# Splitting the RMS-norm scale broadcast into two generator steps, and moving attention's query loads and output stores to another DMA-issuing engine

A Trainium2 kernel in Tile, reviewed for correctness before it was run.

## The reference

~~~python
import math
import jax, jax.numpy as jnp
from jax import lax
import numpy as np
D_MODEL = 1024
BATCH = 1
SEQ = 1024
DEPTH = 2
GRID_W = 64
CTX_LEN = 256
N_HEADS = 4
HEAD_DIM = 64
V_DIM = 2 * HEAD_DIM
QK_WIDTH = N_HEADS * 2 * HEAD_DIM
ATTN_WIDTH = N_HEADS * V_DIM
SSM_WIDTH = D_MODEL // 4
SSM_P = 16
SSM_G = SSM_WIDTH // SSM_P
SSM_N = 64
FNET_WIDTH = D_MODEL // 4
FNET_G = 4
FNET_C = FNET_WIDTH // FNET_G
MIX_WIDTH = ATTN_WIDTH + SSM_WIDTH + FNET_WIDTH
IN_WIDTH = 2 * QK_WIDTH + ATTN_WIDTH + SSM_WIDTH + FNET_WIDTH
D_FF = 4 * D_MODEL
Q_BLOCK = 128
ROPE_BASE = 10000.0
EPS = 1e-6
kernel_name = 'hybrid_diffattn_s5_fnet_dit_block'
def rms_norm(x, g):
    xf = x.astype(jnp.float32)
    y = xf * lax.rsqrt(jnp.mean(xf * xf, axis=-1, keepdims=True) + EPS)
    return (y * g.astype(jnp.float32)).astype(x.dtype)
def axial_rope_tables(n_tokens):
    rows = n_tokens // GRID_W
    t = jnp.arange(rows * GRID_W)
    row = (t // GRID_W).astype(jnp.float32)
    col = (t % GRID_W).astype(jnp.float32)
    n_freq = HEAD_DIM // 4
    inv = jnp.power(ROPE_BASE, -jnp.arange(n_freq, dtype=jnp.float32) / n_freq)
    ang = jnp.concatenate([row[:, None] * inv, col[:, None] * inv], axis=-1)
    return jnp.cos(ang), jnp.sin(ang)
def apply_rope(x, cos, sin):
    half = x.shape[-1] // 2
    x1 = x[..., :half].astype(jnp.float32)
    x2 = x[..., half:].astype(jnp.float32)
    cos = cos[None, :, None, None, :]
    sin = sin[None, :, None, None, :]
    return jnp.concatenate([x1 * cos - x2 * sin, x2 * cos + x1 * sin], axis=-1).astype(x.dtype)
def diff_attention(q, k, v, lam):
    b, lq, h, _, dh = q.shape
    nb = lq // Q_BLOCK
    qb = jnp.moveaxis(q.reshape(b, nb, Q_BLOCK, h, 2, dh), 1, 0)
    scale = dh ** -0.5
    def one_block(qblk):
        s = jnp.einsum('bqhmd,bkhmd->bmhqk', qblk, k).astype(jnp.float32) * scale
        p = jax.nn.softmax(s, axis=-1)
        w = p[:, 0] - lam * p[:, 1]
        return jnp.einsum('bhqk,bkhd->bqhd', w.astype(v.dtype), v)
    out = lax.map(one_block, qb)
    return jnp.moveaxis(out, 0, 1).reshape(b, lq, h, v.shape[-1])
def zoh_discretise(a_re, a_im, log_dt, b_re, b_im):
    f32 = jnp.float32
    a_re = a_re.astype(f32)
    a_im = a_im.astype(f32)
    dt = jnp.exp(log_dt.astype(f32))[:, None]
    mag = jnp.exp(dt * a_re)
    ab_re = mag * jnp.cos(dt * a_im)
    ab_im = mag * jnp.sin(dt * a_im)
    den = a_re * a_re + a_im * a_im
    n_re = ab_re - 1.0
    f_re = (n_re * a_re + ab_im * a_im) / den
    f_im = (ab_im * a_re - n_re * a_im) / den
    b_re = b_re.astype(f32)
    b_im = b_im.astype(f32)
    bb_re = f_re[..., None] * b_re - f_im[..., None] * b_im
    bb_im = f_re[..., None] * b_im + f_im[..., None] * b_re
    return ab_re, ab_im, bb_re, bb_im
def _affine_combine(e1, e2):
    a1r, a1i, b1r, b1i = e1
    a2r, a2i, b2r, b2i = e2
    return (a2r * a1r - a2i * a1i,
            a2r * a1i + a2i * a1r,
            a2r * b1r - a2i * b1i + b2r,
            a2r * b1i + a2i * b1r + b2i)
def s5_scan(u, disc, s0, reverse):
    ab_re, ab_im, bb_re, bb_im = disc
    b, l, _ = u.shape
    uf = u.astype(jnp.float32).reshape(b, l, SSM_G, SSM_P)
    if reverse:
        uf = uf[:, ::-1]
    bu_re = jnp.einsum('blgp,gnp->blgn', uf, bb_re)
    bu_im = jnp.einsum('blgp,gnp->blgn', uf, bb_im)
    if s0 is not None:
        s0_re, s0_im = s0
        bu_re = bu_re.at[:, 0].add(ab_re * s0_re - ab_im * s0_im)
        bu_im = bu_im.at[:, 0].add(ab_re * s0_im + ab_im * s0_re)
    a_re = jnp.broadcast_to(ab_re, bu_re.shape)
    a_im = jnp.broadcast_to(ab_im, bu_im.shape)
    _, _, s_re, s_im = lax.associative_scan(_affine_combine, (a_re, a_im, bu_re, bu_im), axis=1)
    return s_re, s_im
def s5_readout(states, c_re, c_im, reverse):
    s_re, s_im = states
    y = (jnp.einsum('blgn,gpn->blgp', s_re, c_re.astype(jnp.float32))
         - jnp.einsum('blgn,gpn->blgp', s_im, c_im.astype(jnp.float32)))
    if reverse:
        y = y[:, ::-1]
    b, l = y.shape[:2]
    return y.reshape(b, l, SSM_WIDTH)
def s5_glu(y, p):
    h = jax.nn.gelu(y)
    return h * jax.nn.sigmoid(h @ p['w_glu'] + p['b_glu'])
def s5_mixer(u_x, u_c, p, ctx_out):
    d_skip = p['ssm_d'].astype(jnp.float32)
    y_x = d_skip * u_x.astype(jnp.float32)
    y_c = d_skip * u_c.astype(jnp.float32) if ctx_out else None
    for direction in range(2):
        rev = direction == 1
        disc = zoh_discretise(p['ssm_a_re'][direction], p['ssm_a_im'][direction],
                              p['ssm_log_dt'][direction], p['ssm_b_re'][direction],
                              p['ssm_b_im'][direction])
        st_c = s5_scan(u_c, disc, None, rev)
        st_x = s5_scan(u_x, disc, (st_c[0][:, -1], st_c[1][:, -1]), rev)
        y_x = y_x + s5_readout(st_x, p['ssm_c_re'][direction], p['ssm_c_im'][direction], rev)
        if ctx_out:
            y_c = y_c + s5_readout(st_c, p['ssm_c_re'][direction], p['ssm_c_im'][direction], rev)
    out_x = s5_glu(y_x.astype(u_x.dtype), p)
    out_c = s5_glu(y_c.astype(u_c.dtype), p) if ctx_out else None
    return out_x, out_c
def fourier_mix(h, w_fnet):
    b, l, _ = h.shape
    hf = h.astype(jnp.float32).reshape(b, l, FNET_G, FNET_C)
    z = jnp.fft.fftn(hf, axes=(1, 3), norm='ortho').real.astype(h.dtype)
    return jnp.einsum('blgc,gcd->blgd', z, w_fnet).reshape(b, l, FNET_WIDTH)
def sq_relu_mlp(h, p):
    return jnp.square(jax.nn.relu(h @ p['w_ff1'])) @ p['w_ff2']
def split_proj(proj):
    b, l, _ = proj.shape
    o1 = QK_WIDTH
    o2 = 2 * QK_WIDTH
    o3 = o2 + ATTN_WIDTH
    o4 = o3 + SSM_WIDTH
    q = proj[..., :o1].reshape(b, l, N_HEADS, 2, HEAD_DIM)
    k = proj[..., o1:o2].reshape(b, l, N_HEADS, 2, HEAD_DIM)
    v = proj[..., o2:o3].reshape(b, l, N_HEADS, V_DIM)
    return q, k, v, proj[..., o3:o4], proj[..., o4:]
def trunk_layer(x, ctx, c_act, cctx_act, rope, p, layer_idx, ctx_out):
    cos, sin = rope
    b, l, _ = x.shape
    bc, lc, _ = ctx.shape
    mod_x = (c_act @ p['w_mod'] + p['b_mod'])[:, None, :]
    mod_c = (cctx_act @ p['w_mod'] + p['b_mod'])[None, None, :]
    sh1x, sc1x, g1x, sh2x, sc2x, g2x = jnp.split(mod_x, 6, axis=-1)
    sh1c, sc1c, g1c, sh2c, sc2c, g2c = jnp.split(mod_c, 6, axis=-1)
    hx = rms_norm(x, p['g_norm1']) * (1.0 + sc1x) + sh1x
    hc = rms_norm(ctx, p['g_norm1']) * (1.0 + sc1c) + sh1c
    qx, kx, vx, ux, fx = split_proj(hx @ p['w_in'])
    qc, kc, vc, uc, fc = split_proj(hc @ p['w_in'])
    f32 = jnp.float32
    lam_init = 0.8 - 0.6 * math.exp(-0.3 * layer_idx)
    lam = (jnp.exp(jnp.sum(p['lam_q1'].astype(f32) * p['lam_k1'].astype(f32)))
           - jnp.exp(jnp.sum(p['lam_q2'].astype(f32) * p['lam_k2'].astype(f32))) + lam_init)
    qx = apply_rope(rms_norm(qx, p['g_qnorm']), cos, sin)
    kx = apply_rope(rms_norm(kx, p['g_knorm']), cos, sin)
    kc = rms_norm(kc, p['g_knorm'])
    k_all = jnp.concatenate([kc, kx], axis=1)
    v_all = jnp.concatenate([vc, vx], axis=1)
    ax = rms_norm(diff_attention(qx, k_all, v_all, lam), p['g_subln']) * (1.0 - lam_init)
    sx, sc = s5_mixer(ux, uc, p, ctx_out)
    mix_x = jnp.concatenate([ax.reshape(b, l, ATTN_WIDTH), sx, fourier_mix(fx, p['w_fnet'])], axis=-1)
    x = x + g1x * (mix_x @ p['w_out'])
    x = x + g2x * sq_relu_mlp(rms_norm(x, p['g_norm2']) * (1.0 + sc2x) + sh2x, p)
    if ctx_out:
        qc = rms_norm(qc, p['g_qnorm'])
        ac = rms_norm(diff_attention(qc, kc, vc, lam), p['g_subln']) * (1.0 - lam_init)
        mix_c = jnp.concatenate([ac.reshape(bc, lc, ATTN_WIDTH), sc, fourier_mix(fc, p['w_fnet'])], axis=-1)
        ctx = ctx + g1c * (mix_c @ p['w_out'])
        ctx = ctx + g2c * sq_relu_mlp(rms_norm(ctx, p['g_norm2']) * (1.0 + sc2c) + sh2c, p)
    return x, ctx
def setup_inputs(seed: int = 0) -> dict:
    key = jax.random.key(seed)
    ks = jax.random.split(key, 32)
    f32 = jnp.float32
    def nrm(k, shape, s):
        return jax.random.normal(k, shape, f32) * s
    n_idx = jnp.arange(SSM_N, dtype=f32)
    return {
        'x': nrm(ks[0], (BATCH, SEQ, D_MODEL), 1.0),
        'c': nrm(ks[1], (BATCH, D_MODEL), 1.0),
        'ctx': nrm(ks[2], (BATCH, CTX_LEN, D_MODEL), 1.0),
        'c_ctx': nrm(ks[3], (D_MODEL,), 1.0),
        'w_mod': nrm(ks[4], (DEPTH, D_MODEL, 6 * D_MODEL), 0.5 * D_MODEL ** -0.5),
        'b_mod': nrm(ks[5], (DEPTH, 6 * D_MODEL), 0.02),
        'g_norm1': 1.0 + nrm(ks[6], (DEPTH, D_MODEL), 0.02),
        'w_in': nrm(ks[7], (DEPTH, D_MODEL, IN_WIDTH), D_MODEL ** -0.5),
        'g_qnorm': 1.0 + nrm(ks[8], (DEPTH, HEAD_DIM), 0.02),
        'g_knorm': 1.0 + nrm(ks[9], (DEPTH, HEAD_DIM), 0.02),
        'lam_q1': nrm(ks[10], (DEPTH, HEAD_DIM), 0.1),
        'lam_k1': nrm(ks[11], (DEPTH, HEAD_DIM), 0.1),
        'lam_q2': nrm(ks[12], (DEPTH, HEAD_DIM), 0.1),
        'lam_k2': nrm(ks[13], (DEPTH, HEAD_DIM), 0.1),
        'g_subln': 1.0 + nrm(ks[14], (DEPTH, V_DIM), 0.02),
        'ssm_a_re': -0.5 + nrm(ks[15], (DEPTH, 2, SSM_G, SSM_N), 0.01),
        'ssm_a_im': jnp.pi * n_idx + nrm(ks[16], (DEPTH, 2, SSM_G, SSM_N), 0.01),
        'ssm_log_dt': jax.random.uniform(ks[17], (DEPTH, 2, SSM_G), f32,
                                         minval=math.log(1e-3), maxval=math.log(1e-1)),
        'ssm_b_re': nrm(ks[18], (DEPTH, 2, SSM_G, SSM_N, SSM_P), (2 * SSM_P) ** -0.5),
        'ssm_b_im': nrm(ks[19], (DEPTH, 2, SSM_G, SSM_N, SSM_P), (2 * SSM_P) ** -0.5),
        'ssm_c_re': nrm(ks[20], (DEPTH, 2, SSM_G, SSM_P, SSM_N), 0.5),
        'ssm_c_im': nrm(ks[21], (DEPTH, 2, SSM_G, SSM_P, SSM_N), 0.5),
        'ssm_d': nrm(ks[22], (DEPTH, SSM_WIDTH), 0.5),
        'w_glu': nrm(ks[23], (DEPTH, SSM_WIDTH, SSM_WIDTH), SSM_WIDTH ** -0.5),
        'b_glu': nrm(ks[24], (DEPTH, SSM_WIDTH), 0.02),
        'w_fnet': nrm(ks[25], (DEPTH, FNET_G, FNET_C, FNET_C), FNET_C ** -0.5),
        'w_out': nrm(ks[26], (DEPTH, MIX_WIDTH, D_MODEL), MIX_WIDTH ** -0.5),
        'g_norm2': 1.0 + nrm(ks[27], (DEPTH, D_MODEL), 0.02),
        'w_ff1': nrm(ks[28], (DEPTH, D_MODEL, D_FF), D_MODEL ** -0.5),
        'w_ff2': nrm(ks[29], (DEPTH, D_FF, D_MODEL), D_FF ** -0.5),
    }
def reference(x, c, ctx, c_ctx, w_mod, b_mod, g_norm1, w_in, g_qnorm, g_knorm,
              lam_q1, lam_k1, lam_q2, lam_k2, g_subln, ssm_a_re, ssm_a_im, ssm_log_dt,
              ssm_b_re, ssm_b_im, ssm_c_re, ssm_c_im, ssm_d, w_glu, b_glu, w_fnet,
              w_out, g_norm2, w_ff1, w_ff2):
    rope = axial_rope_tables(x.shape[1])
    c_act = jax.nn.silu(c)
    cctx_act = jax.nn.silu(c_ctx)
    for i in range(DEPTH):
        p = {
            'w_mod': w_mod[i], 'b_mod': b_mod[i], 'g_norm1': g_norm1[i], 'w_in': w_in[i],
            'g_qnorm': g_qnorm[i], 'g_knorm': g_knorm[i],
            'lam_q1': lam_q1[i], 'lam_k1': lam_k1[i], 'lam_q2': lam_q2[i], 'lam_k2': lam_k2[i],
            'g_subln': g_subln[i],
            'ssm_a_re': ssm_a_re[i], 'ssm_a_im': ssm_a_im[i], 'ssm_log_dt': ssm_log_dt[i],
            'ssm_b_re': ssm_b_re[i], 'ssm_b_im': ssm_b_im[i],
            'ssm_c_re': ssm_c_re[i], 'ssm_c_im': ssm_c_im[i], 'ssm_d': ssm_d[i],
            'w_glu': w_glu[i], 'b_glu': b_glu[i], 'w_fnet': w_fnet[i], 'w_out': w_out[i],
            'g_norm2': g_norm2[i], 'w_ff1': w_ff1[i], 'w_ff2': w_ff2[i],
        }
        x, ctx = trunk_layer(x, ctx, c_act, cctx_act, rope, p, i, i < DEPTH - 1)
    return x
_drawn_inputs = setup_inputs
def setup_inputs(seed=0):
    import zlib
    import numpy as np
    out = dict(_drawn_inputs(seed))
    spreads = {}
    factors = {'g_norm1': 8.0,
     'g_qnorm': 8.0,
     'g_knorm': 8.0,
     'lam_q1': 8.0,
     'lam_k1': 8.0,
     'lam_q2': 4.611,
     'lam_k2': 3.901,
     'g_subln': 8.0,
     'ssm_a_re': 8.0,
     'w_glu': 3.545,
     'b_glu': 8.0,
     'g_norm2': 4.57}
    for name, (base, spread) in spreads.items():
        noise = np.random.default_rng([zlib.crc32(name.encode()), seed]).standard_normal(out[name].shape)
        drawn = base * np.exp(spread * noise) if base else spread * noise
        out[name] = __import__('jax').numpy.asarray(drawn.astype(out[name].dtype))
    for name, factor in factors.items():
        out[name] = (out[name] * factor).astype(out[name].dtype)
    return out
~~~

## The kernel before

This version passed the check below.

Parts that the change does not touch are left out, as marked.

~~~python
import math
from itertools import chain
from contextlib import ExitStack, contextmanager, nullcontext
import numpy as np
import concourse.bacc as bacc
import concourse.bass as bass
import concourse.tile as tile
from concourse import mybir
from concourse.bass_utils import run_bass_kernel_spmd
from concourse.masks import make_identity
F32 = mybir.dt.float32
F32R = mybir.dt.float32r
BF16 = mybir.dt.bfloat16
I32 = mybir.dt.int32
AF = mybir.ActivationFunctionType
ALU = mybir.AluOpType
AX = mybir.AxisListType
DEPTH = 2
D = 1024
SEQ = 1024
CTX = 256
TOK = SEQ + CTX
NH = 4
DH = 64
SG = 16
SN = 64
SP = 16
NCH = TOK // 8
FF = 4096
EPS = 1e-6
KD = D // 128
GROUPS = ((0, 512), (512, 512), (1024, 256))
_INS = ('x', 'c', 'ctx', 'c_ctx', 'w_mod', 'b_mod', 'g_norm1', 'w_in', 'g_qnorm', 'g_knorm',
# ... lines 34 to 58 left out
class Block:
    def __init__(self, ctx, tc, io, out):
# ... lines 61 to 65 left out
        self.pools['pd'] = ctx.enter_context(tc.tile_pool(name='pd', bufs=1, space=bass.MemoryType.DRAM))
    @contextmanager
    def scope(self, psum=None, **bufs):
        old = dict(self.pools)
        with ExitStack() as ctx:
            for n, b in bufs.items():
                self.pools[n] = ctx.enter_context(self.tc.tile_pool(name=self.nm(n + '_'), bufs=b, reuse_waits='tile'))
            for n, b in (psum or {}).items():
                self.pools[n] = ctx.enter_context(self.tc.tile_pool(
# ... lines 75 to 82 left out
    def tl(self, pool, shape, dt=F32):
        return self.pools[pool].tile(list(shape), dt, tag=pool, name=self.nm(pool + '_t'))
# ... lines 85 to 98 left out
    def psmall(self, shape, tag, bufs, dt=F32):
        return self.pools['psm'].tile(list(shape), dt, tag=tag, name=self.nm(tag), bufs=bufs)
    def sm(self, cols, dt=F32):
        return self.psmall([128, 32], self.smtag, 5, dt)[:, 0:cols]
    def c1(self, shape, name, dt=F32):
        return self.pools['cst'].tile(list(shape), dt, tag=name, name=self.nm(name))
    def dram(self, shape, name):
        return self.pools['pd'].tile(list(shape), F32, tag=name, name=name)
# ... lines 107 to 132 left out
    def load_raw(self):
# ... lines 134 to 140 left out
        for j, n in enumerate(('ssm_a_re', 'ssm_a_im')):
            for l in range(2):
                small.append((ab[l * 16:l * 16 + 16, j].rearrange('g (d n) -> g d n', d=2), io[n][l].rearrange('d g n -> g d n')))
        for l in range(2):
            for d in range(2):
                small.append((scr[d * 64:d * 64 + 64, 2, l * 16:l * 16 + 16], io['ssm_log_dt'][l, d:d + 1].to_broadcast([64, 16])))
        small.append((rows[0:8], io['c'].rearrange('o (k p) -> (o k) p', p=128)))
        small.append((rows[8:16], io['c_ctx'].rearrange('(k p) -> k p', p=128)))
        o = 16
        for n, m in (('g_norm1', 16), ('g_norm2', 16), ('b_glu', 4)):
            small.append((rows[o:o + m], io[n].rearrange('l (k p) -> (l k) p', p=128)))
            o += m
        small.append((rows[52:54], io['g_subln']))
        small.append((bm, io['b_mod'].rearrange('l (k p) -> (l k) p', p=128)))
        xv = io['x'].rearrange('o (c i) d -> (o c) i d', i=8)
        cv = io['ctx'].rearrange('o (c i) d -> (o c) i d', i=8)
        raw = []
        for t in range(10):
# ... lines 159 to 161 left out
            else:
                for i4 in range(4):
                    dma(r[i4 * 32:i4 * 32 + 32], cv[:, t * 4 + i4 - 32])
            raw.append(r)
            for a, b in small[t * 2:t * 2 + 2]:
                dma(a, b)
        return raw, rows, bm, scr, ab
    def setup(self, rows, bm):
        nc, io = self.nc, self.io
        self.idn = self.c1([128, 128], 'idn')
        make_identity(nc, self.idn)
        self.ones = self.c1([128, 128], 'ones')
        nc.vector.memset(self.ones, 1.0)
        self.mhalf = self.c1([128, 16], 'mhalf')
        nc.vector.memset(self.mhalf, -0.5)
# ... lines 177 to 179 left out
        p = self.pb((128, 54))
        nc.tensor.transpose(p, rows[0:54], self.idn[0:54, 0:54])
        self.vc = self.c1([128, 54], 'vc')
        nc.vector.tensor_copy(self.vc, p)
# ... lines 184 to 190 left out
        p = self.pb((128, 96))
        nc.tensor.transpose(p, bm, self.idn[0:96, 0:96])
        self.bmod = self.c1([128, 2, 48], 'bmod')
        nc.vector.tensor_copy(self.bmod, p.rearrange('p (l k) -> p l k', l=2))
        self.mod = [self.c1([128, 48, 2], f'mod{l}') for l in range(DEPTH)]
        self.am = [[self.c1([128, KD, 2], f'am{l}{j}') for j in range(2)] for l in range(DEPTH)]
        self.XD = self.dram([KD, 128, TOK], 'XD')
        self.MD = self.dram([KD, 128, TOK], 'MD')
        self.QD = self.dram([10, 2, 128, 512], 'QD')
        self.KD = self.dram([NH, 2, 128, TOK], 'KD')
        self.UF = self.dram([TOK, 512], 'UF')
        self.HD = self.dram([SG, SP, 8, NCH], 'HD')
# ... lines 203 to 229 left out
        return [t[k // 2][:, k % 2] for k in range(KD)]
    def load_x(self, raws):
        nc, io = self.nc, self.io
        X = self.xtiles()
        ssq = self.c1([128, 10], 'ssq0')
        rb = []
        for g, (s, w) in enumerate(GROUPS):
            nt = w // 128
            raw = raws[g * 4:g * 4 + nt]
            for t, r in enumerate(raw):
                jk = self.tl('qk', [128, D], BF16)
                nc.scalar.activation(jk, r, AF.Square, accum_out=ssq[:, g * 4 + t:g * 4 + t + 1])
            for k in range(KD):
                p = self.pb()
                for t in range(nt):
                    nc.tensor.transpose(p[:, t * 128:(t + 1) * 128], raw[t][:, k * 128:(k + 1) * 128], self.idn)
                if k % 2:
                    nc.vector.tensor_copy(X[k][:, s:s + w], p[:, :w])
                else:
                    nc.scalar.copy(X[k][:, s:s + w], p[:, :w])
        ms, rs = self.sm(10), self.sm(10)
        nc.vector.tensor_scalar(ms, ssq, 1.0 / D, EPS, ALU.mult, ALU.add)
        self.rsqrt(ms, rs, 10)
        for g, (s, w) in enumerate(GROUPS):
            rb.append(self.norm_rb(rs[:, g * 4:], w))
        return X, rb
    def mod_apply(self, l, j0, nb, pv):
        nc = self.nc
        mod = self.mod[l][:, j0:j0 + nb, :]
        bs = self.bmod[:, l, j0:j0 + nb].unsqueeze(2).to_broadcast([128, nb, 2])
        nc.vector.tensor_tensor(mod, pv[:, :, 0:2], bs, ALU.add)
        if pv.shape[2] == 4:
            nc.vector.tensor_tensor(mod, pv[:, :, 2:4], mod, ALU.add)
        for m, gn in ((1, self.gn1), (4, self.gn2)):
            lo, hi = max(j0, m * 8), min(j0 + nb, m * 8 + 8)
            if lo < hi:
                nc.vector.scalar_tensor_tensor(self.am[l][m // 4][:, lo - m * 8:hi - m * 8], self.mod[l][:, lo:hi, :], 1.0,
                                               gn[:, l, lo - m * 8:hi - m * 8].unsqueeze(2).to_broadcast([128, hi - lo, 2]),
                                               ALU.add, ALU.mult)
    def mod_first(self, l):
        nc, io = self.nc, self.io
        W0 = []
        cs = self.c1([128, KD, 4], 'cs', F32R)
        cf = self.c1([128, KD, 4], 'cf')
        ca = self.cact.rearrange('p v k -> p k v')
        nc.vector.memset(cf, 0.0)
        nc.vector.tensor_copy(cf[:, :, 0:2], ca)
        nc.scalar.copy(cs[:, :, 0:2], ca)
        nc.vector.tensor_tensor(cs[:, :, 2:4], ca, cs[:, :, 0:2], ALU.subtract)
# ... lines 279 to 281 left out
        for b in range(2):
# ... lines 283 to 299 left out
            for j in range(2):
                o = self.tl('qk', (4, 512))
                (nc.scalar.copy, nc.vector.tensor_copy)[j](o, ps[j])
                for i in range(4):
                    nc.tensor.transpose(pt[:, j * 4 + i], o[:, i * 128:i * 128 + 128], self.idn[0:4, 0:4])
            self.mod_apply(l, b * 8, 8, pt)
        return W0
    def mod_rest(self, l, blocks, wt, at, dve, n=512, gate=False):
        nc, io = self.nc, self.io
        nb = n // 128
        def reduce(b, acc):
            if gate:
                r = self.sm(8).rearrange('p (i v) -> p i v', v=2)
                for v in range(2):
                    p = self.pf((128, 4, 128))
                    for i in range(nb):
                        nc.tensor.transpose(p[:, i], acc[v][:, i * 128:i * 128 + 128], self.idn)
                    nc.vector.reduce_sum(r[:, :, v], p, axis=AX.X)
                self.mod_apply(l, b * nb, nb, r)
                return
            p = self.pf((128, nb, 2))
            for i in range(nb):
                for v in range(2):
                    nc.tensor.matmul(p[:, i, v:v + 1], acc[v][:, i * 128:i * 128 + 128], self.ones[:, 0:1],
                                     start=(i + v == 0), stop=(i + v == nb), skip_group_check=True)
            self.mod_apply(l, b * nb, nb, p)
        prev = None
        for b in blocks:
            if n < 512 and prev is not None:
                reduce(*prev)
                prev = None
            acc = [at([128, n]) for _ in range(2)]
            for k in range(KD):
# ... lines 333 to 347 left out
                if k % 2 == 1:
                    yield
                if prev is not None and k == 3:
                    reduce(*prev)
                    prev = None
# ... lines 353 to 356 left out
    def mod_pe(self, l, blocks):
        nc, io = self.nc, self.io
        bursts = [(b, hf) for b in blocks for hf in range(2)]
        def load(i):
            b, hf = bursts[i]
            ws = []
            for q in range(4):
                w = self.tl('t2' if i % 2 else ('r2', 'r2', 'r2', 'mw')[q], [128, 512])
                nc.sync.dma_start(w, io['w_mod'][l, (hf * 4 + q) * 128:(hf * 4 + q + 1) * 128, b * 512:b * 512 + 512])
                ws.append(w)
            return ws
        nxt = load(0)
        yield
        for i, (b, hf) in enumerate(bursts):
            ws = nxt
            if i + 1 < len(bursts):
                nxt = load(i + 1)
            if hf == 0:
                p = self.pb()
            for q in range(4):
                nc.tensor.matmul(p[q * 32:q * 32 + 32], self.cw[:, hf * 4 + q], ws[q], start=(hf == 0), stop=(hf == 1),
                                 skip_group_check=True)
            yield
            if hf:
                o = self.bg((128, 512))
                nc.scalar.copy(o, p)
                pt = self.pb((128, 4, 4, 32))
                for j in range(4):
                    nc.tensor.transpose(pt[:, j].rearrange('p q v -> p (q v)'), o[:, j * 128:j * 128 + 128], self.idn)
                r = self.sm(8).rearrange('p (j v) -> p j v', v=2)
                nc.vector.reduce_sum(r, pt[:, :, :, 0:2].rearrange('p j q v -> p j v q'), axis=AX.X)
                self.mod_apply(l, b * 4, 4, r)
                yield
    def norm_rb(self, rs, w):
        nc = self.nc
        dg = self.t2()
        for t in range(w // 128):
            nc.vector.tensor_scalar(dg[:, t * 128:(t + 1) * 128], self.idn, rs[:, t:t + 1], None, ALU.mult)
        rb = self.pb()
        nc.tensor.matmul(rb[:, :w], self.ones, dg[:, :w], start=True, stop=True)
        return rb
    def norm_stats(self, X, s, w):
        nc = self.nc
        nt = w // 128
        acc = []
        for k in range(KD):
            q = self.tl('acc' if k == 1 else 't2', (128, 512))
            nc.scalar.activation(q[:, :w], X[k][:, s:s + w], AF.Square)
            if k < 2:
                acc.append(q)
            else:
                a, eng = (acc[1], nc.gpsimd) if k in (3, 5) else (acc[0], nc.vector)
                eng.tensor_tensor(a[:, :w], a[:, :w], q[:, :w], ALU.add)
                if k == KD - 1:
                    nc.vector.tensor_tensor(acc[0][:, :w], acc[0][:, :w], acc[1][:, :w], ALU.add)
            yield
        ps = self.pb((128, nt))
        for t in range(nt):
            nc.tensor.matmul(ps[:, t:t + 1], acc[0][:, t * 128:(t + 1) * 128], self.ones[:, 0:1],
                             start=(t == 0), stop=(t == nt - 1), skip_group_check=True)
        ms, rs = self.sm(nt), self.sm(nt)
        nc.vector.tensor_scalar(ms, ps, 1.0 / D, EPS, ALU.mult, ALU.add)
        self.rsqrt(ms, rs, nt)
        yield
        yield self.norm_rb(rs, w)
    def norm(self, X, H, L, s, w, A, B):
        for rb in self.norm_stats(X, s, w):
            yield
        self.norm_apply(X, H, L, s, w, rb[:, :w], A, B)
        yield
    def norm_apply(self, X, H, L, s, w, rb, A, B, shared=True):
        nc = self.nc
        v = 0 if s < SEQ else 1
        for k in range(KD):
            t = self.t2()
            nc.vector.scalar_tensor_tensor(t[:, :w], X[k][:, s:s + w], A[:, k, v:v + 1], rb, ALU.mult, ALU.mult)
            nc.scalar.activation(H[k][:, s:s + w], t[:, :w], AF.Identity, bias=B[:, k, v:v + 1])
            if shared and k in (1, 4):
                nc.scalar.activation(t[:, :w], t[:, :w], AF.Identity, bias=B[:, k, v:v + 1])
                nc.gpsimd.tensor_tensor(L[k][:, s:s + w], t[:, :w], H[k][:, s:s + w], ALU.subtract)
            else:
                nc.vector.scalar_tensor_tensor(L[k][:, s:s + w], t[:, :w], B[:, k, v:v + 1], H[k][:, s:s + w],
                                               ALU.add, ALU.subtract)
    def norm1(self, X, rb, between):
        with self.tc.high_priority():
            W0 = self.mod_first(0)
            H, L = self.pairs()
            chunks = ((0, 256), (256, 256), (512, 512), (1024, 256))
            for s, w in chunks[:1]:
                self.norm_apply(X, H, L, s, w, rb[0][:, s:s + w], self.am[0][0], self.mod[0][:, 0:8, :], False)
        for s, w in chunks[1:]:
            o = s % 512
            self.norm_apply(X, H, L, s, w, rb[s // 512][:, o:o + w], self.am[0][0], self.mod[0][:, 0:8, :], False)
            if s == 256:
                for _ in between:
# ... lines 452 to 459 left out
    def rope_tables(self, l):
# ... lines 461 to 465 left out
        for j, n in enumerate(('g_qnorm', 'g_knorm')):
            g = self.c1([128, 64], f'g{j}')
            nc.sync.dma_start(g, io[n][l:l + 1, :].to_broadcast([128, 64]))
            if j == 0:
                nc.vector.tensor_scalar(g, g, DH ** -0.5, None, ALU.mult)
            self.gq.append(g)
            gs = self.c1([128, 64], 'gs')
            nc.vector.tensor_scalar(gs[:, 0:32], g[:, 32:64], -1.0, None, ALU.mult)
            nc.vector.tensor_copy(gs[:, 32:64], g[:, 0:32])
            tb = self.tl('rt', [128, 2, 8, 64])
            for h, (a, w) in enumerate(((cs, g), (sn, gs))):
                w = w.rearrange('p (s d) -> p s d', s=2).unsqueeze(1).to_broadcast([128, 8, 2, 32])
                nc.vector.tensor_tensor(tb[:, h].rearrange('p t (s d) -> p t s d', s=2), a, w, ALU.mult)
            self.rope.append(tb)
    def qk_post(self, p, j, t, dst):
        nc = self.nc
        v = nc.vector
# ... lines 483 to 485 left out
        nc.scalar.activation(sq, p, AF.Square)
        ss, rs = self.sm(8), self.sm(8)
        v.reduce_sum(ss, sq, axis=AX.X)
        v.tensor_scalar(ss, ss, 1.0 / DH, EPS, ALU.mult, ALU.add)
        self.rsqrt(ss, rs, 8)
        if t < 8:
            tc, ts = (self.rope[j][:, h, t].unsqueeze(1).to_broadcast([128, 8, 64]) for h in range(2))
            v.tensor_tensor(dst, n, tc, ALU.mult)
            halves = [x.rearrange('p h (s d) -> p h s d', s=2) for x in (sq, n, ts)]
            v.tensor_tensor(halves[0], halves[1][:, :, ::-1], halves[2], ALU.mult)
            v.tensor_tensor(dst, dst, sq, ALU.add)
        else:
            v.tensor_tensor(dst, n, self.gq[j].unsqueeze(1).to_broadcast([128, 8, 64]), ALU.mult)
        v.tensor_tensor(dst, dst, rs.unsqueeze(2).to_broadcast([128, 8, 64]), ALU.mult)
    def stack(self, dst, x):
        nc = self.nc
        p = self.pb((128, 4, 128))
        for h in range(NH):
            nc.tensor.transpose(p[:, h], x[:, 2 * h:2 * h + 2].rearrange('p m d -> p (m d)'), self.idn)
        st = [self.t2((128, 4, 128), F32R) for _ in range(2)]
        self.split(p, *st)
        for e in range(2):
            nc.sync.dma_start(dst[e], st[e].bitcast(F32))
    def in_weights(self, l, j, ks=range(KD), eng=None):
        W = []
        for k in ks:
# ... lines 512 to 514 left out
            self.split(r, w[:, 0], w[:, 1], eng)
            W.append(w)
        return W
    def in_proj(self, l, H, L, V, W0, pre):
# ... lines 519 to 521 left out
        for j in (3, 1, 0):
            W = W0 if j == 3 else self.in_weights(l, j)
            for t in range(10):
                if last and t >= 8 and j == 0:
                    continue
                if j == 3 and t and pre is not None:
                    next(pre, None)
                cols = 256 if (last and t >= 8 and j == 3) else 512
# ... lines 530 to 536 left out
                if j < 2:
                    q = self.tl('qk', (128, 8, 64))
                    self.qk_post(p.rearrange('p (h d) -> p h d', h=8), j, t, q)
                    late.append(([self.KD[:, e, :, ts].rearrange('h p c -> p h c') if j else
                                  self.QD[t, e].rearrange('p (h c) -> p h c', h=NH) for e in range(2)], q))
                else:
                    f = self.t2()
# ... lines 544 to 553 left out
        W = self.in_weights(l, 2)
        for half in range(2):
            for t in range(10):
# ... lines 557 to 563 left out
                if half == 0:
                    if t % 5 == 0:
                        V.append(self.tl('kv', [128, 5, 512]))
                    nc.scalar.copy(V[t // 5][:, t % 5], p)
                else:
                    v = V[t // 5][:, t % 5]
                    nc.vector.tensor_tensor(v, v, p, ALU.add)
                if t % 2 and late:
                    self.stack(*late.pop(0))
                if t % 2:
                    yield
    def attention(self, l, V):
        nc = self.nc
        ST = []
        def load_k(h):
            ST.append([self.s5([128, TOK], F32R) for _ in range(2)])
            for m in range(2):
                for e in range(2):
                    nc.sync.dma_start(ST[h][m][e * 64:e * 64 + 64].bitcast(F32), self.KD[h, e, m * 64:m * 64 + 64])
        def load_q(t, pool='qs'):
            QS = [self.tl(pool, [128, 2, 4, 128], F32R) for _ in range(2)]
            for e in range(2):
                src = self.QD[t, e].rearrange('(m d) c -> d m c', m=2)
                for r in range(2):
                    dst = QS[e][r * 64:r * 64 + 64].rearrange('p m h c -> p m (h c)')
                    nc.sync.dma_start(dst.bitcast(F32), src)
            return QS
        def scores(h, t, QS, n):
            full = t < 8
            def product(dst, m, a, b):
                for e in range(2):
                    nc.tensor.matmul(dst, QS[e][:, m, h], ST[h][m][:, a:b], start=(e == 0), stop=(e == 1))
            C = self.pb((128, 2, CTX))
            for m in range(2):
                product(C[:, m], m, SEQ, TOK)
            mx = self.psmall([128, 2, 2], 'mx', 4)
            sm = self.psmall([128, 2, 2], 'es', 5)
            nc.vector.tensor_reduce(mx[:, :, 0], C, AX.X, ALU.max, negate=True)
            PR = [E[m][n % 4] for m in range(2)]
            for m in range(2):
                if full:
                    S = self.tl('s', [128, SEQ])
                    for a in (0, 512):
                        product(S[:, a:a + 512], m, a, a + 512)
                    nc.vector.tensor_reduce(mx[:, m, 1:2], S, AX.X, ALU.max, negate=True)
                    nc.vector.tensor_tensor(mx[:, m, 0:1], mx[:, m, 0:1], mx[:, m, 1:2], ALU.min)
                    nc.scalar.activation(PR[m][:, 0:SEQ], S, AF.Exp, bias=mx[:, m, 0:1], accum_out=sm[:, m, 1:2])
                nc.scalar.activation(PR[m][:, SEQ:TOK], C[:, m], AF.Exp, bias=mx[:, m, 0:1], accum_out=sm[:, m, 0:1])
            if full:
                nc.vector.tensor_tensor(sm[:, :, 0], sm[:, :, 0], sm[:, :, 1], ALU.add)
# ... lines 614 to 625 left out
        def values(h, t, PR, r0, AX4, ssq, n):
            WT = WTS[n % 2]
            full = t < 8
            po = self.pb((128, 384))
            o = po[:, 256:384]
            for s, w in ((SEQ, CTX), (0, 512), (512, 512))[:3 if full else 1]:
                p = po[:, 0:256] if s == SEQ else self.pb()
                for c in range(0, w, 128):
                    nc.tensor.transpose(p[:, c:c + 128], PR[:, s + c:s + c + 128], self.idn)
                nc.scalar.copy(WT[:, s:s + w], p[:, :w])
            ks = (8, 9, 0, 1, 2, 3, 4, 5, 6, 7)[:10 if full else 2]
            for c, kt in enumerate(ks):
                nc.tensor.matmul(o, WT[:, kt * 128:(kt + 1) * 128], V[kt // 5][:, kt % 5, h * 128:(h + 1) * 128],
                                 start=(c == 0), stop=(c == len(ks) - 1))
            nc.vector.tensor_scalar(AX4[:, h], o, r0, None, ALU.mult)
            jk = self.tl('jk', [128, 128])
            nc.scalar.activation(jk, AX4[:, h], AF.Square, accum_out=ssq[:, h:h + 1])
            if h == NH - 1:
                ms, rs = self.sm(4), self.sm(4)
                nc.vector.tensor_scalar(ms, ssq, 1.0 / 128, EPS, ALU.mult, ALU.add)
                self.rsqrt(ms, rs, 4)
                nc.gpsimd.tensor_tensor(AX4, AX4, rs.unsqueeze(2).to_broadcast([128, NH, 128]), ALU.mult)
        def finish(t, AX4, pool='ot'):
            p = self.pb((128, 4, 128))
            for a in range(NH):
                nc.tensor.transpose(p[:, a], AX4[:, a], self.idn)
            OT = self.tl(pool, [128, 4, 128])
            nc.scalar.activation(OT, p, AF.Copy, scale=self.gsub[:, l:l + 1])
            nc.sync.dma_start(self.MD[0:NH, :, t * 128:(t + 1) * 128].rearrange('h p c -> p h c'), OT)
        pend, done = [], []
        load_k(0)
        order = range(8) if l == DEPTH - 1 else (0, 1, 2, 8, 3, 4, 9, 5, 6, 7)
        nxt = load_q(0, 'w4')
        for h in range(1, NH):
            load_k(h)
        E = [[self.s5([128, TOK]) for _ in range(4)] for _ in range(2)]
        ww = self.tl('kv', [128, 2, TOK])
        WTS = [ww[:, i] for i in range(2)]
        for i, t in enumerate(order):
            QS = nxt
            if i + 1 < len(order):
                nxt = load_q(order[i + 1])
            AX4 = self.tl('ax' if i + 1 < len(order) else 't2', [128, 4, 128])
            ssq = self.psmall([128, 4], 'ssq', 3)
            for h in range(NH):
                old = pend.pop(0) if len(pend) > 2 else None
                if old is not None:
                    w = combine(*old[:4])
                pend.append((h, t, *scores(h, t, QS, i * NH + h), AX4, ssq, i * NH + h))
                if old is not None:
                    values(*old[:2], *w, *old[4:])
                if h == 2 and len(done) > 1:
                    finish(*done.pop(0))
                yield
            done.append((t, AX4))
        for old in pend:
            values(*old[:2], *combine(*old[:4]), *old[4:])
# ... lines 683 to 685 left out
    def ssm_setup(self, scr, raw):
        nc, io = self.nc, self.io
        v = nc.vector
        N = 32
        ar, ai, dt = (scr[:, i] for i in range(3))
        p = self.pf((128, 2, N))
        for j in range(2):
            nc.tensor.transpose(p[:, j], raw[:, j], self.idn[0:32, 0:32])
        v.tensor_copy(ar, p[:, 0])
        v.tensor_copy(ai, p[:, 1])
# ... lines 696 to 720 left out
        PW = self.bg([128, 9, 2, N])
# ... lines 722 to 726 left out
        for a in (1, 2, 4):
            tm = [pw[:, i, 0:a] for i in range(4)]
            src = PW[:, 1:1 + a]
            mul = [PW[:, a, j].unsqueeze(1).to_broadcast([128, a, N]) for j in range(2)]
            dst = PW[:, 1 + a:1 + 2 * a]
            self.cmul(e, (dst[:, :, 0], dst[:, :, 1]), (src[:, :, 0], src[:, :, 1]), mul, tm)
        den, nr, t0, t1 = (scr[:, 7 + i] for i in range(4))
        ab = (PW[:, 1, 0], PW[:, 1, 1])
# ... lines 735 to 749 left out
        for l in range(2):
            ls = slice(l * 16, l * 16 + 16)
            PT = self.bg([128, 2, 8, 2, SG])
# ... lines 753 to 757 left out
        WT = self.tl('pt', [128, 26, 2, N])
# ... lines 759 to 763 left out
        for i, o, n, k in ((0, 2, 2, 1), (0, 4, 4, 2), (0, 8, 4, 3), (4, 12, 4, 3), (16, 18, 2, 5), (16, 20, 4, 6), (16, 24, 2, 7)):
            tm = [pw[:, j, 0:n] for j in range(4)]
            mul = [cs[:, j, k + 1].unsqueeze(1).to_broadcast([128, n, N]) for j in range(2)]
            src, dst = WT[:, i:i + n], WT[:, o:o + n]
            self.cmul(e, (dst[:, :, 0], dst[:, :, 1]), (src[:, :, 0], src[:, :, 1]), mul, tm)
        for l in range(2):
            for b in (0, 4):
                WS = self.tl('pu', [128, 4, 52, 2])
                nc.scalar.copy(WS, WT[:, :, :, l * 16 + b * 2:l * 16 + b * 2 + 8].rearrange('p k j (b g) -> p b (k j) g', g=2))
                nc.sync.dma_start(self.WD[l][b:b + 4].rearrange('b p k j g -> p b (k j g)'), WS.rearrange('p b k g -> p b (k g)'))
    def ssm_weights(self, l, dma):
        nc, io = self.nc, self.io
        v = nc.vector
        if l == 0:
            r = self.bg((32, 16))
            dma.dma_start(r, io['ssm_d'].rearrange('l (g p) -> (l g) p', p=16))
            p = self.pf((16, 32))
            nc.tensor.transpose(p, r, self.idn[0:32, 0:32])
            self.Dd = self.c1([16, 32], 's_d')
            v.tensor_copy(self.Dd, p)
# ... lines 784 to 789 left out
        BB = self.bg([128, 2, SG, SP])
# ... lines 791 to 793 left out
        CC = self.bg([128, 2, SG, SP])
        for j, n in enumerate(('ssm_c_re', 'ssm_c_im')):
            for b in range(2):
                r = self.bg((128, 2, 64))
                dma.dma_start(r, io[n][l, :, b * 8:b * 8 + 8].rearrange('d g p n -> (g p) d n'))
                p = self.pf((128, 128))
                nc.tensor.transpose(p, r.rearrange('p d n -> p (d n)'), self.idn)
                nc.scalar.copy(CC[:, j, b * 8:b * 8 + 8].rearrange('p g q -> p (g q)'), p)
        dma.dma_start(self.BD[l][:, 1], CC)
    def ssm_params(self, l, eng, eng2):
        nc = self.nc
        PT = self.tl('pt', [128, 2, 8, 2, SG])
# ... lines 806 to 808 left out
        def products(b):
            gs = slice(b * 2, b * 2 + 2)
            sh = [128, 2, 8, SP]
            BW = self.tl('bw', [128, 264])
            BC = BW[:, 0:160].rearrange('p (e g q) -> p e g q', e=5, g=2)
            WT = BW[:, 160:264].rearrange('p (k j g) -> p j g k', k=26, j=2)
# ... lines 815 to 821 left out
            BV = self.bg([128, 2, 2, 128])
            R = self.bg([128, 2, 2, 128])
            oo = ([BV[:, j] for j in range(2)], [R[:, :, j] for j in range(2)])
            for h, (a, c, dst) in enumerate(((pv, bb, oo[0]), (pr, cc, oo[1]))):
                o = [d.rearrange('p g (i q) -> p g i q', q=SP) for d in dst]
                for i, op in enumerate((ALU.subtract, ALU.add)):
                    en = nc.vector if l == 0 and h == 1 and b % 2 == 0 else eng
# ... lines 829 to 834 left out
        def kernels(b, BC, WT, BV, R):
            g0 = b * 2
            VT = self.tl(small, [128, 2, 2, 128])
            p = self.pf((128, 2, 2, 128))
            for g in range(2):
                for j in range(2):
                    nc.tensor.transpose(p[:, g, j], BV[:, j, g], self.idn)
            nc.scalar.copy(VT, p)
            KF = self.tl(small, [16, 2, 15 * SP])
# ... lines 844 to 854 left out
            for g in range(2):
                nc.vector.scalar_tensor_tensor(KF[:, g, 112:128], self.idn[0:16, 0:16],
                                               self.Dd[:, l * 16 + g0 + g:l * 16 + g0 + g + 1],
                                               KF[:, g, 112:128], ALU.mult, ALU.add)
# ... lines 859 to 861 left out
        def twists(b, BC, WT, BV, R):
            TB = self.tl(small, [128, 2, 2, NCH])
# ... lines 864 to 884 left out
        for b in range(9):
            cur = products(b) if b < 8 else None
            if prev is not None:
                kernels(b - 1, *prev)
                twists(b - 1, *prev)
            prev = cur
            yield
    def ssm(self, l):
# ... lines 893 to 896 left out
        HH = work[:, 0]
        ut = self.tl('kv', [128, 2560])
        U = ut[:, 0:2048].rearrange('c (j f) -> c j f', j=8)
# ... lines 900 to 904 left out
        def load(b):
            PA = self.tl('pa', [128, 2, 5, 128])
# ... lines 907 to 912 left out
            CS = self.bg([128, 2, 2, NCH])
            nc.sync.dma_start(CS, self.CD[l][b])
            return PA, CS
        def states(b, PA, CS):
# ... lines 917 to 919 left out
            UC = x1(2, 32)[:, :, 0:128]
            UM = ut[:, 2048:2304].rearrange('c (g f) -> c g f', g=2)
            for dst, src in ((UC, uc), (UM, U[:, :, g0 * 16:g0 * 16 + 32])):
                for g in range(2):
                    nc.scalar.copy(dst[:, g].rearrange('c (j q) -> c j q', j=8), src[:, :, g * 16:g * 16 + 16])
            p = self.pf((128, 2, NCH))
            for g in range(2):
                nc.tensor.transpose(p[:, g, 0:32], UC[:, g], self.idn[0:32, 0:32])
                nc.tensor.transpose(p[:, g, 32:160], UM[:, g], self.idn)
            UT = x1(b % 2)
            nc.scalar.copy(UT, p)
            VS = self.bg([128, 2, 2, NCH])
            for g in range(2):
                p = self.pf((128, 2, NCH))
                for j in range(2):
                    nc.tensor.matmul(p[:, j], PA[:, g, 1 + j], UT[:, g], start=True, stop=True)
                nc.scalar.copy(VS[0:64, :, g], p[0:64])
                nc.scalar.copy(VS[64:128, :, g, 0:32], p[64:128, :, 0:32][:, :, ::-1])
# ... lines 938 to 951 left out
            S = VS
# ... lines 953 to 963 left out
        def readout(b, PA, UT, S):
            g0 = b * 2
            y = self.pf((128, 2, NCH))
            for g in range(2):
                nc.tensor.matmul(y[:, g, c0:], PA[:, g, 0], UT[:, g, c0:], start=True, stop=False)
                nc.tensor.matmul(y[:, g, c0:], PA[:, g, 3], S[:, 0, g, c0:], start=False, stop=False)
                nc.tensor.matmul(y[:, g, c0:], PA[:, g, 4], S[:, 1, g, c0:], start=False, stop=True)
            yv = y[:, :, c0:]
            sq, y4 = (x1(2 + i)[:, :, c0:] for i in range(2))
# ... lines 973 to 984 left out
        for b in range(9):
            cur = (b, states(b, *nxt)) if b < 8 else None
            yield
            if prev is not None:
                readout(prev[0], *prev[1])
            if b < 7:
# ... lines 991 to 994 left out
    def glu(self, l):
# ... lines 996 to 1004 left out
        for o in range(2):
            for (s, w) in GROUPS[:2 if last else 3]:
# ... lines 1007 to 1013 left out
                nc.vector.scalar_tensor_tensor(th, th, 1.0, hv[o], ALU.add, ALU.mult)
                nc.sync.dma_start(self.MD[4 + o][:, s:s + w], th.rearrange('p a b -> p (a b)'))
            yield
    def fnet(self, l):
# ... lines 1018 to 1027 left out
        for hf in range(2):
            for s in range(2):
                nc.tensor.matmul(p[:, hf, s], d64[:, s], wb[:, hf], start=True, stop=True)
        BD = self.tl('fb', [128, 2, 256])
        nc.vector.tensor_copy(BD.rearrange('p h c -> p (h c)'), p.rearrange('p h s c -> p (h s c)'))
        MM = self.tl('kv', [128, 2, TOK])
        M = [MM[:, b] for b in range(2)]
# ... lines 1035 to 1050 left out
        for hf in range(2):
            X = [self.bg([128, 512]) for _ in range(2)]
            for e in range(2):
                nc.scalar.copy(X[e], ps[hf][e])
            P, Q = self.pf((128, 2, 256)), self.pf((128, 2, 256))
            for e in range(2):
                nc.tensor.matmul(P[:, e], BD[:, hf, 0:128], X[e][:, 0:256], start=True, stop=True)
            for e in range(2):
                nc.tensor.matmul(Q[:, e], BD[:, hf, 128:256], X[e][:, 256:512], start=True, stop=True)
            nc.tensor.matmul(Q[:, 0, 0:1], BD[:, hf, 0:128], X[0][:, 256:257], start=True, stop=True, skip_group_check=True)
            pc = self.bg([128, 2, 256])
            nc.scalar.copy(pc, P)
            dst = M[hf][:, 0:SEQ].rearrange('c (i e p) -> c e p i', i=4, e=2)
            pv, qv = (a.rearrange('c e (p i) -> c e p i', i=4) for a in (pc, Q))
            for e in range(2):
                v.tensor_tensor(dst[:, e, 0:64], pv[:, e], qv[:, e], ALU.add)
            v.tensor_tensor(dst[:, 1, 64:128], pv[:, 1, ::-1, ::-1], qv[:, 1, ::-1, ::-1], ALU.subtract)
            v.tensor_tensor(dst[:, 0, 64:128, 1:4], pv[:, 0, ::-1, 3:0:-1], qv[:, 0, ::-1, 3:0:-1], ALU.subtract)
            v.tensor_tensor(dst[:, 0, 65:128, 0], pv[:, 0, 63:0:-1, 0], qv[:, 0, 63:0:-1, 0], ALU.subtract)
            nc.scalar.copy(M[hf][:, 0:1], pc[:, 0, 0:1])
            nc.scalar.copy(M[hf][:, 64:65], Q[:, 0, 0:1])
            yield
        if not last:
# ... lines 1074 to 1077 left out
            for hf in range(2):
# ... lines 1079 to 1081 left out
                X = self.bg([128, 512])
# ... lines 1083 to 1090 left out
        for hf in range(2):
            nc.sync.dma_start(self.MD[6 + hf][:, 0:n], M[hf][:, 0:n])
    def out_proj(self, l, fill):
        nc, io = self.nc, self.io
        groups = GROUPS if l < DEPTH - 1 else ((0, 512), (512, 256), (768, 256))
        X = self.xtiles()
        H, L = self.pairs()
        wo = io['w_out'][l].rearrange('(k p) c -> p k c', p=128)
        def mix(g):
            s, w = groups[g]
            for k in range(KD):
                r = self.r2()
                nc.sync.dma_start(r[:, :w], self.MD[k][:, s:s + w])
                self.split(r[:, :w], H[k][:, s:s + w], L[k][:, s:s + w])
        def weights(c):
            W = [self.tl('w4' if c < 4 else 'wo', [128, KD, 128], F32R) for _ in range(2)]
# ... lines 1107 to 1111 left out
        W = {0: weights(0)}
# ... lines 1113 to 1139 left out
    def ffn(self, l, X, H, L, pre, fill, tail):
# ... lines 1141 to 1145 left out
        def up(f):
            W = [self.w4([128, KD, 128], F32R) for _ in range(2)]
# ... lines 1148 to 1164 left out
        def down(f):
            W = [self.w4([128, D], F32R) for _ in range(2)]
# ... lines 1167 to 1286 left out
    def run(self):
        W0 = [None] * DEPTH
        tail = None
        for l in range(DEPTH):
            with self.dense(4, bg=7, qk=3, rope=1, rt=2):
# ... lines 1292 to 1306 left out
                V = []
# ... lines 1308 to 1329 left out
def kernel(**inputs):
# ... lines 1331 to 1334 left out
    io = {n: nc.dram_tensor(f'in_{n}_dram', list(a.shape), F32, kind='ExternalInput').ap() for n, a in arrays.items()}
    shape = list(arrays['x'].shape)
    out = nc.dram_tensor('out_0_dram', shape, F32, kind='ExternalOutput').ap()
# ... lines 1338 to 1344 left out
~~~

## The change

The norm's broadcast of 1/rms is split. `norm_dg` builds the scaled diagonal on the Vector engine, and one generator step later `norm_rb` multiplies it by ones on the Tensor engine. The matmul then finds its operand ready, and the PSUM tile is consumed at once instead of being held across a yield. In attention, the query loads and the stores of finished heads are issued from the Scalar engine's queue, which takes load off the sync queue.

~~~diff
--- before.py
+++ after.py
@@ -250,9 +250,9 @@
         ms, rs = self.sm(10), self.sm(10)
         nc.vector.tensor_scalar(ms, ssq, 1.0 / D, EPS, ALU.mult, ALU.add)
         self.rsqrt(ms, rs, 10)
         for g, (s, w) in enumerate(GROUPS):
-            rb.append(self.norm_rb(rs[:, g * 4:], w))
+            rb.append(self.norm_rb(self.norm_dg(rs[:, g * 4:], w), w))
         return X, rb
     def mod_apply(self, l, j0, nb, pv):
         nc = self.nc
         mod = self.mod[l][:, j0:j0 + nb, :]
@@ -386,15 +386,16 @@
                 r = self.sm(8).rearrange('p (j v) -> p j v', v=2)
                 nc.vector.reduce_sum(r, pt[:, :, :, 0:2].rearrange('p j q v -> p j v q'), axis=AX.X)
                 self.mod_apply(l, b * 4, 4, r)
                 yield
-    def norm_rb(self, rs, w):
-        nc = self.nc
+    def norm_dg(self, rs, w):
         dg = self.t2()
         for t in range(w // 128):
-            nc.vector.tensor_scalar(dg[:, t * 128:(t + 1) * 128], self.idn, rs[:, t:t + 1], None, ALU.mult)
+            self.nc.vector.tensor_scalar(dg[:, t * 128:(t + 1) * 128], self.idn, rs[:, t:t + 1], None, ALU.mult)
+        return dg
+    def norm_rb(self, dg, w):
         rb = self.pb()
-        nc.tensor.matmul(rb[:, :w], self.ones, dg[:, :w], start=True, stop=True)
+        self.nc.tensor.matmul(rb[:, :w], self.ones, dg[:, :w], start=True, stop=True)
         return rb
     def norm_stats(self, X, s, w):
         nc = self.nc
         nt = w // 128
@@ -417,12 +418,16 @@
         ms, rs = self.sm(nt), self.sm(nt)
         nc.vector.tensor_scalar(ms, ps, 1.0 / D, EPS, ALU.mult, ALU.add)
         self.rsqrt(ms, rs, nt)
         yield
-        yield self.norm_rb(rs, w)
+        dg = self.norm_dg(rs, w)
+        yield
+        yield dg
     def norm(self, X, H, L, s, w, A, B):
-        for rb in self.norm_stats(X, s, w):
-            yield
+        for dg in self.norm_stats(X, s, w):
+            if dg is None:
+                yield
+        rb = self.norm_rb(dg, w)
         self.norm_apply(X, H, L, s, w, rb[:, :w], A, B)
         yield
     def norm_apply(self, X, H, L, s, w, rb, A, B, shared=True):
         nc = self.nc
@@ -585,9 +590,9 @@
             for e in range(2):
                 src = self.QD[t, e].rearrange('(m d) c -> d m c', m=2)
                 for r in range(2):
                     dst = QS[e][r * 64:r * 64 + 64].rearrange('p m h c -> p m (h c)')
-                    nc.sync.dma_start(dst.bitcast(F32), src)
+                    nc.scalar.dma_start(dst.bitcast(F32), src)
             return QS
         def scores(h, t, QS, n):
             full = t < 8
             def product(dst, m, a, b):
@@ -650,9 +655,9 @@
             for a in range(NH):
                 nc.tensor.transpose(p[:, a], AX4[:, a], self.idn)
             OT = self.tl(pool, [128, 4, 128])
             nc.scalar.activation(OT, p, AF.Copy, scale=self.gsub[:, l:l + 1])
-            nc.sync.dma_start(self.MD[0:NH, :, t * 128:(t + 1) * 128].rearrange('h p c -> p h c'), OT)
+            nc.scalar.dma_start(self.MD[0:NH, :, t * 128:(t + 1) * 128].rearrange('h p c -> p h c'), OT)
         pend, done = [], []
         load_k(0)
         order = range(8) if l == DEPTH - 1 else (0, 1, 2, 8, 3, 4, 9, 5, 6, 7)
         nxt = load_q(0, 'w4')
~~~

## The check

The check is the build for the chip, then a run in the instruction-level simulator with its race detector on. The run must end, and the outputs must be finite and agree with the reference within bounds. The ways it can end:

A. it passes
B. a data race: two accesses to the same memory (SBUF, PSUM or DRAM) that nothing orders, a PSUM bank conflict among them
C. a semaphore race: a wait that different increments can meet, or an increment or clear that is not ordered with a wait and can change what the wait sees
D. deadlock or hang: instructions wait on each other for ever, whether the build finds the cycle, the simulator stops, or the run times out
E. NaN or inf turns up in an output or on the way
F. wrong values: finite, but they differ from the reference by more than the check allows
G. a read of memory that was never written or still holds another tile's data, or an access out of bounds
H. the build refuses the kernel: no space, an operand or instruction that the hardware rules do not allow, or a check of the builder such as low-precision accumulation
I. the chip stops the program with an error

## The review, before the run

**Generator protocol.** This comes first because H and L must be written before their consumers in code order.
- Before, `norm` suspended 8 times for the k loop, once after `self.rsqrt(ms, rs, nt)` and once with `rb`. `norm_apply` ran on the 11th `next`.
- After, it suspends 8 times, once after rsqrt and once after `norm_dg`. The 11th `next` receives `dg`, skips the yield through `if dg is None`, exhausts `norm_stats`, and runs `norm_rb` and `norm_apply`.
- `norm_apply` is therefore still on the 11th step and the final yield on the same step. Callers that count steps, such as `next(pre, None)` in `in_proj`, see the same progress, so no read of H moves ahead of its write.
- `dg` is bound to the tile when the loop ends, because the tile is the last value yielded.

**Call sites.** `load_x` passes `self.norm_dg(rs[:, g * 4:], w)` into `norm_rb`, with the same operands as before. A caller in the omitted lines that still passes `rs` to `norm_rb`, or takes `rb` from `norm_stats`, would break. None is visible, and the two shown callers were both updated.

**Slots of `t2`.** `dg` now lives across one yield.
- `acc[0]` is also a `t2` tile. It already lives from k=0 to the `ps` matmuls, across 8 or more yields, while the interleaved work takes `t2` tiles of its own.
- In code order the `ps` matmuls release `acc[0]` before `dg` is written, so a norm still holds one long-lived `t2` tile at a time.
- `mod_pe` may hold four `t2` tiles for an odd burst, but its `p` was opened in the even burst. Those tiles drain without needing `dg`.

**PSUM slots.** `rb` was held across a yield and is now allocated and read within one step, so pressure on `pb` falls. The fillers' `pb` tiles now come before `rb`, and `dg` waits behind them. `ps` waited behind such tiles in the same way while `acc[0]` was held, and that version built.

**Query loads.** The writer of `QS` is now a DMA issued from ACT and its readers are the score matmuls.
- The four transfers fill disjoint 64-partition halves of two tiles.
- Their source `QD` is a DRAM pool tile, so the wait on the stores in `stack` is tracked.
- Reuse of a `qs` slot waits on PE. The scheduler places the DMA only after the releasing reads, so ACT's in-order queue should not form a cycle.

**Output stores.** The riskiest pair is `nc.scalar.activation(OT, ...)` followed by `nc.scalar.dma_start(..., OT)`.
- Both are in ACT's stream, and the sequencer could issue the DMA before the activation has landed.
- Tile models engines and sequencers as separate processors and emits that semaphore wait.
- `out_proj` reads `MD` through `nc.sync`, and the dependency on a DRAM tile crosses queues. The Trainium skill, "DMA: Bandwidth & Descriptors", says that sharing a queue is no substitute for waiting on a DMA's completion when a later DMA reads what it wrote, so the old version already relied on semaphores and loses no ordering here.

**DMA legality.** That page puts both SP and ACT on hardware descriptor generation. There is no cast: `dst.bitcast(F32)` matches the F32 source, and `OT` and `MD` are both F32. Shapes and access patterns are unchanged, and descriptor counts stay far below the limit.

**Semaphores.** Nothing is hand-written. Tile assigns DMA semaphores for ACT-issued transfers as it does for SP.

**Numerics.** `dg` is the same `idn * rs` and the matmul against `ones` is the same. No arithmetic changes, and `dg[:, :w]` is fully written because w is a multiple of 128.

**Least trusted place.** The longer `dg` lifetime inside interleaved generators deserves the least trust, because the buffer count of `t2` is not visible. The `acc[0]` precedent largely closes it. The ACT-to-ACT handoff of `OT` comes next.

Chances: A 0.85, B 0.03, C 0.01, D 0.05, E 0.005, F 0.015, G 0.015, H 0.025, I 0.005.

Forecast: A

## The result

The version passed the check. It also gave the right result on a Trainium2 chip.

## Which parts matter

Each of these was run through the same check:

- the change without its part at lines 589 to 589 (from `nc.sync.dma_start(dst.bitcast(F32), src)`) of the kernel before: passed the check
- the change without its part at lines 654 to 654 (from `nc.sync.dma_start(self.MD[0:NH, :, t * 128:(t + 1) * 128].rearrange('h`) of the kernel before: passed the check

## Why

**The generator hand-off.** The risk was that `norm` would do its work a step earlier or later than its callers expect.
- In the kernel before, `norm_stats` yields 8 times in the `k` loop, once after `self.rsqrt(ms, rs, nt)` and once at `yield self.norm_rb(rs, w)`. `norm` passes on all 10, so `norm_apply` runs on the 11th `next`.
- In the kernel after, the 10 bare yields are the 8 of the loop, the one after rsqrt and the one after `dg = self.norm_dg(rs, w)`. The extra `yield dg` is swallowed by `if dg is None`, so `norm_rb` now runs on the 11th, and `norm_apply` still does.
- Dropping that test would add a twelfth step. H and L would be written only on the 12th `next`, which a caller that stops after 11 never makes (not run).

**The operand of the broadcast matmul.** `dg` is now written on step 10 and read on step 11. The matmul reads the tile that `norm_dg` wrote, so the write-before-read order is tracked as before. `load_x` was changed with it: `self.norm_rb(self.norm_dg(rs[:, g * 4:], w), w)`. Left as it was, it would have passed the narrow `rs` slice where a 128-by-`w` diagonal is needed (not run).

**Slots.** `dg` now holds a `t2` slot across one yield. `acc[0]`, also `t2`, already held one across the 8 yields of the loop. Its last readers, the `ps` matmuls, come before `dg` in code order, so one norm does not keep both. On the PSUM side `norm` no longer holds `rb` across a yield. The buffer count of `t2` is not printed. That the count suffices is shown by the run that ended.

**Query loads on ACT.** In code order, `load_q(order[i + 1])` stands before the scores of trip i. If its `qs` slot is one that an earlier trip used, the reads that free it are score matmuls already in the code, and so are the ACT exponentials those matmuls may wait on. In that case the load waits on work that stands earlier in the code. Had the slot belonged to trip i itself, the load would wait on later matmuls, whichever queue issued it (not run). `QD` is a DRAM pool tile, written through `nc.sync` in `stack` and read through `nc.scalar`. Access tracking orders the two in both directions, layer 1's rewrite after layer 0's reads included.

**Output stores on ACT.** `OT` is written by an ACT activation and read by a DMA that the ACT sequencer issues. Tile counts engine, sequencer and DMA separately and emits the wait. Hand-written code that trusted ACT's program order could let the DMA start before the activation landed (not run). `MD` is read back through `nc.sync` in `mix`, ordered by the same tracking.

**What the runs decide.** The full change passed. So did the change with only the query loads put back on `nc.sync`, and the change with only the output stores put back. Neither queue move is needed for the other to pass the check.

**What they do not settle.** No run leaves out the norm split alone, and none puts back both queue moves at once. Slot margins and any gain in time are not shown.

## On a chip

The version also gave the right result on a Trainium2 chip, so for that run nothing about values is left open. One right run does not rule out an ordering fault that appears only under other DMA timing; the Trainium skill's page "DMA: Bandwidth & Descriptors" says DMAs are ordered by completion semaphores and not by their queue. Whether issuing from ACT saves time is not shown, and the same page says that all issuing engines share the same 16 DMA engines.

## The review in hindsight

The forecast was right. The step that decided it was the count of `next` calls: 10 bare yields before and after, with `norm_apply` "still on the 11th step". The comparison of `dg` with the longer-lived `acc[0]` then closed the slot question as far as the printed code allows.

Two places were thinner than they could have been. On the query loads the review wrote that ACT's in-order queue "should not form a cycle" and did not place waiter and holder in code order. The order of `load_q(order[i + 1])` and `scores` shows that a reused slot must come from an earlier trip if the load is not to wait on later matmuls.

For `QD` and `MD` it checked only reads after writes. Both tiles serve both layers, so layer 1's writes must also wait for layer 0's reads, and those now cross from one queue to the other. Access tracking covers this, but the review did not say so. Neither gap changed the result.

## What to carry to other kernels

When a generator's value is produced one step earlier or later, count the `next` calls on both sides and check that the last consumer still falls on the same step. When a tile's life is stretched across a yield, look for a tile of the same tag that already lives longer and see whether the two overlap. When a DMA moves to another issuing engine, check each of its buffers for read-after-write and for reuse, across layers too. Sharing a queue is no substitute for waiting on a DMA's completion when a later DMA reads what it wrote, so that wait must remain.
